# A change to a kernel

A Trainium2 kernel in Tile. Each change is traced through the code before it is run; then its result is given, and at the end why.

## The inputs

From the reference program:

~~~python
D_MODEL = 1024
BATCH = 1
SEQ = 256
DEPTH = 2
CTX_LEN = 256
GRID_W = 64
N_MOD = 9
EPS = 1e-6
FFN_RESIDUAL = 0.5
D_FF = 2816
HEAD_DIM = 64
ROPE_PAIRS = HEAD_DIM // 4
ROPE_THETA = 10000.0
BLOCK = 128
A_HEADS = 8
A_KV = 2
WINDOW = 128
B_HEADS = 8
B_KV = 2
C_HEADS = 4
C_HEAD_DIM = 128
C_CONV = 5
MLSTM_CHUNK = 64
F_BIAS_LO = 3.0
F_BIAS_HI = 6.0
A_WIDTH = A_HEADS * HEAD_DIM
A_KV_WIDTH = A_KV * HEAD_DIM
B_WIDTH = B_HEADS * HEAD_DIM
B_KV_WIDTH = B_KV * HEAD_DIM
C_WIDTH = C_HEADS * C_HEAD_DIM
BRANCH_WIDTH = 512
N_BRANCH = 3
IN_SIZES = (A_WIDTH, A_KV_WIDTH, A_KV_WIDTH, B_WIDTH, B_KV_WIDTH, B_KV_WIDTH, C_WIDTH, C_WIDTH, C_WIDTH, C_WIDTH, 4 * C_HEADS, N_BRANCH * D_MODEL)
IN_WIDTH = sum(IN_SIZES)
kernel_name = 'hybrid_diffusion_trunk'
_drawn_inputs = setup_inputs
def setup_inputs(seed: int = 0) -> dict:
    key = jax.random.key(seed)
    ks = jax.random.split(key, 20)
    f32 = jnp.float32
    def nrm(k, shape, scale):
        return jax.random.normal(k, shape, f32) * scale
    L = DEPTH
    i_bias = nrm(ks[15], (L, 2, C_HEADS), 0.1)
    f_bias = jnp.linspace(F_BIAS_LO, F_BIAS_HI, C_HEADS, dtype=f32) + nrm(ks[16], (L, 2, C_HEADS), 0.1)
    return {
        'x': nrm(ks[0], (BATCH, SEQ, D_MODEL), 1.0),
        'c': nrm(ks[1], (BATCH, D_MODEL), 1.0),
        'ctx': nrm(ks[2], (BATCH, CTX_LEN, D_MODEL), 1.0),
        'c_ctx': nrm(ks[3], (D_MODEL,), 1.0),
        'w_ada': nrm(ks[4], (L, D_MODEL, N_MOD * D_MODEL), 0.5 * D_MODEL ** -0.5),
        'b_ada': nrm(ks[5], (L, N_MOD * D_MODEL), 0.01),
        'norm_g': 1.0 + nrm(ks[6], (L, 6, D_MODEL), 0.02),
        'ffn_w_gate': nrm(ks[7], (L, 2, D_MODEL, D_FF), D_MODEL ** -0.5),
        'ffn_w_up': nrm(ks[8], (L, 2, D_MODEL, D_FF), D_MODEL ** -0.5),
        'ffn_w_down': nrm(ks[9], (L, 2, D_FF, D_MODEL), D_FF ** -0.5),
        'w_in': nrm(ks[10], (L, D_MODEL, IN_WIDTH), D_MODEL ** -0.5),
        'attn_sink': nrm(ks[11], (L, A_HEADS), 0.5),
        'qk_norm_g': 1.0 + nrm(ks[12], (L, 2, HEAD_DIM), 0.02),
        'conv_w': nrm(ks[13], (L, C_CONV, 2 * C_WIDTH), C_CONV ** -0.5),
        'conv_b': nrm(ks[14], (L, 2 * C_WIDTH), 0.01),
        'mlstm_gate_b': jnp.stack([i_bias, f_bias], axis=2).reshape(L, 4 * C_HEADS),
        'mlstm_norm_g': 1.0 + nrm(ks[17], (L, C_WIDTH), 0.02),
        'w_branch': nrm(ks[18], (L, N_BRANCH, BRANCH_WIDTH, D_MODEL), BRANCH_WIDTH ** -0.5),
        'w_out': nrm(ks[19], (L, D_MODEL, D_MODEL), D_MODEL ** -0.5),
    }
def setup_inputs(seed=0):
    import zlib
    import numpy as np
    out = dict(_drawn_inputs(seed))
    spreads = {}
    factors = {'norm_g': 3.604,
     'attn_sink': 8.0,
     'qk_norm_g': 8.0,
     'conv_b': 50.845,
     'mlstm_norm_g': 7.449}
    for name, (base, spread) in spreads.items():
        noise = np.random.default_rng([zlib.crc32(name.encode()), seed]).standard_normal(out[name].shape)
        drawn = base * np.exp(spread * noise) if base else spread * noise
        out[name] = __import__('jax').numpy.asarray(drawn.astype(out[name].dtype))
    for name, factor in factors.items():
        out[name] = (out[name] * factor).astype(out[name].dtype)
    return out
~~~

## The kernel

This version passes the check below. Parts that the changes do not touch are left out, as marked.

~~~python
import math
from contextlib import ExitStack, nullcontext
import numpy as np
import concourse.bass as bass
import concourse.tile as tile
from concourse import mybir
from concourse._compat import with_exitstack
F32 = mybir.dt.float32
F32R = mybir.dt.float32r
BF16 = mybir.dt.bfloat16
I32 = mybir.dt.int32
AF = mybir.ActivationFunctionType
ALU = mybir.AluOpType
AX = mybir.AxisListType
P = 128
# ... lines 16 to 26 left out
C_QA, C_KA, C_VA, C_QB, C_KB, C_VB, C_QM, C_KM, C_VM, C_OM, C_GM, C_GL = (
# ... lines 28 to 32 left out
PAIRS = [(i, j) for i in range(4) for j in range(i + 1)]
PAIR_IX = {p: n for n, p in enumerate(PAIRS)}
N_SLOT = 13
SLOT = 2064
URGENT = 400
N_RAW = 4
N_HI = 5
LA_DMA = 3
N_T512 = 8
ATT_LAG = 2
TURN = 2
# ... lines 44 to 51 stand in the diff
LA_CVT = 2
LA_END = 1
PRE = 4
HELD = 2
class Builder:
    def __init__(self, ctx, tc, a):
        self.tc, self.nc, self.a = tc, tc.nc, a
        pool = lambda name, bufs, **kw: ctx.enter_context(tc.tile_pool(name=name, bufs=bufs, **kw))
# ... lines 60 to 65 left out
        self.pp = pool("psum", 8, space=bass.MemoryType.PSUM)
# ... lines 67 to 73 left out
    def psum(self):
        return self.pp.tile([P, 512], F32, tag="ps", name=self.nm("ps"))
    def slot(self, shape, dt=F32):
        return self.sp.tile(shape, dt, tag="slot", name=self.nm("slot"))
# ... lines 78 to 87 left out
    def unit_src(self, key):
# ... lines 89 to 108 left out
        if kind == "fm":
            _, l, j = key
            return a["w_fm"][l, j], (NK, P), True
        if kind == "br":
            _, l, n, jp = key
            return a["w_br"][l, n, jp], (4, 256), True
        if kind == "out":
            _, l, n, ks = key
            src = a["w_out"][l, ks[0] * P:(ks[-1] + 1) * P, n * 512:(n + 1) * 512]
            return src.rearrange("(k p) c -> p k c", p=P), (len(ks), 512), True
        if kind == "pre":
            _, n, jp, w = key
            return self.pre[n][jp][:, :2 * w].rearrange("p (a b) -> p a b", a=2), (2, w), False
        raise KeyError(key)
    def dma_unit(self, key):
        src, shape, split = self.unit_src(key)
        n = int(np.prod(shape))
        if key[0] == "ada0":
            raw = self.slot([P, *shape])
            for q in range(2):
                self.nc.sync.dma_start(raw[:, q], src[:, q])
            return raw, shape, split
# ... lines 131 to 145 left out
    def run_tasks(self, tasks):
        keys = [k for t in tasks for k in t[0]]
        raws, ready = {}, {}
        nd = ncv = pos = 0
        for ks, fn, *rest in tasks:
            use = pos + len(ks)
            want = min(len(keys), use + (rest[0] if rest else LA_CVT))
            while ncv < want:
                while nd <= ncv:
                    raws[nd] = self.dma_unit(keys[nd])
                    nd += 1
                ready[ncv] = self.cvt_unit(raws.pop(ncv))
                ncv += 1
            while nd < min(len(keys), ncv + LA_DMA):
                raws[nd] = self.dma_unit(keys[nd])
                nd += 1
            fn([ready.pop(i) for i in range(pos, use)])
# ... lines 163 to 177 left out
    def rsqrt(self, ss, n, scale):
# ... lines 179 to 181 left out
        v.tensor_scalar(out=x, in0=ss, scalar1=-0.5 * scale, scalar2=-0.5 * EPS, op0=ALU.mult, op1=ALU.add)
        v.tensor_scalar(out=y.bitcast(I32), in0=x.bitcast(I32), scalar1=-0.5, scalar2=RSQRT_SEED,
                        op0=ALU.mult, op1=ALU.add)
        for _ in range(3):
# ... lines 186 to 190 left out
            v.scalar_tensor_tensor(out=y, in0=t, scalar=1.5, in1=y, op0=ALU.add, op1=ALU.mult)
        return y
    def consts(self):
        nc, a, cp = self.nc, self.a, self.cp
        def load(name, shape, src):
            t = cp.tile(shape, F32, name=name)
            nc.scalar.dma_start(t, src)
            return t
        self.sc = load("sc", [P, NK, 32], a["cT"])
        self.ident = load("ident", [P, P], a["ident"])
        self.X = [self.slot([P, 2, D]) for s in range(2)]
        self.qrow = self.dp.tile([32, P], F32, name="qrow")
        self.pre = [self.dp.tile([4, P, 2 * T], F32, name=f"pre{n}") for n in range(2)]
        self.spill = [self.dp.tile([P, 2, D], F32, name=f"spill{s}") for s in range(2)]
        nc.scalar.activation(out=self.sc, in_=self.sc, func=AF.Silu)
        self.load_x(0, nc.scalar)
        self.ada_consts(0)
    def load_x(self, s, eng):
        eng.dma_start(self.X[s], self.a[("x", "ctx")[s]].rearrange("(b p) d -> p b d", p=P))
    def more_consts(self):
        nc, a, cp = self.nc, self.a, self.cp
        def load(name, shape, src):
# ... lines 213 to 223 left out
        nc.vector.tensor_copy(self.identr, self.ident)
# ... lines 225 to 228 left out
    def load_layer(self, name, shape, src, bufs=1):
# ... lines 230 to 232 left out
    def ada_consts(self, l):
        lp = self.lp
        self.L[l] = dict(
# ... lines 236 to 239 left out
            G=[self.dp.tile([2, D], F32, name=f"gate{l}{k}") for k in range(3)])
# ... lines 241 to 265 left out
    def ada_first(self, h):
        nc, v = self.nc, self.nc.vector
        st = {}
        def mk(k):
            def fn(units):
                if k == 0:
                    st["ps"] = self.psum()
                ps = st["ps"]
                for q in range(2):
                    for m in range(2):
                        r = 64 * q + 32 * m
                        nc.tensor.matmul(ps[r:r + 32, :], self.sc[:, k + q, :], units[0][:, q, m, :],
                                         start=(k == 0), stop=(k == NK - 2), skip_group_check=True)
                if k < NK - 2:
                    return
                src = self.ada_turn(self.ada_row(ps)).rearrange("p (i q m r) -> p q m i r", i=4, q=2, m=2)
                M = self.L[0]
                halves = lambda t: t[:, 0:4].rearrange("p (m h) i -> p h m i", h=2)[:, h]
                for s in range(2):
                    o = halves(M["modT"][:, :, :, s])
                    v.tensor_tensor(out=o, in0=src[:, 0, :, :, s], in1=halves(M["bT"]), op=ALU.add)
                    v.tensor_tensor(out=o, in0=src[:, 1, :, :, s], in1=o, op=ALU.add)
                    v.scalar_tensor_tensor(out=M["A"][:, 0, 4 * h:4 * h + 4, s], in0=M["modT"][:, 2 + h, :, s], scalar=1.0,
                                           in1=M["ngT"][:, 0, 4 * h:4 * h + 4], op0=ALU.add, op1=ALU.mult)
            return fn
        return [([("ada0", h, k)], mk(k), 0 if h else LA_CVT) for k in range(0, NK, 2)]
    def ada_tasks(self, l, ms):
        nc, v = self.nc, self.nc.vector
        out, due = [], []
        def block(m):
            st = {}
            def product(k):
                def fn(units):
# ... lines 299 to 302 left out
                    for s in range(2):
                        c, acc = self.sc[:, k, s:s + 1], st["acc"][s]
                        if k == 0:
                            v.tensor_scalar(out=acc, in0=units[0], scalar1=c, scalar2=None, op0=ALU.mult)
                        else:
                            v.scalar_tensor_tensor(out=acc, in0=units[0], scalar=c, in1=acc, op0=ALU.mult, op1=ALU.add)
                return fn
            def reduce(_):
                ps = st["ps"] = self.psum()
# ... lines 312 to 325 left out
        for m in ms:
            products, ends = block(m)
            for k, fn in enumerate(products):
                out.append(([("ada", l, m, k)], fn))
                if k in (1, PUT) and due:
                    out.append(([], due.pop(0)))
            due = ends
        return out + [([], fn) for fn in due]
    def ada_row(self, ps):
        row = self.t512()
        self.copy(row, ps)
        return row
    def ada_turn(self, row):
        pt = self.psum()
        for i in range(4):
            self.nc.tensor.transpose(pt[:, i * P:(i + 1) * P], row[:, i * P:(i + 1) * P], self.ident)
        return pt
    def ada_put(self, l, m, src):
# ... lines 344 to 346 left out
        v.tensor_tensor(out=M["modT"][:, sl], in0=src, in1=M["bT"][:, sl, :].unsqueeze(3).to_broadcast([P, 2, 4, 2]),
                        op=ALU.add)
        if m % 3 == 1:
# ... lines 350 to 352 left out
            for s in range(2):
                v.scalar_tensor_tensor(out=A[:, :, :, s], in0=M["modT"][:, sl, :, s], scalar=1.0,
                                       in1=ng, op0=ALU.add, op1=ALU.mult)
    def ada_gate(self, l, k, ps):
        nc, v = self.nc, self.nc.vector
        row, b, g = (self.t512() for _ in range(3))
        half = lambda x, j: x[j * 512:(j + 1) * 512].partition_broadcast(1)
        for j in range(2):
            for s in range(2):
# ... lines 362 to 365 left out
                v.tensor_tensor(out=o, in0=ps[r:r + 1, :], in1=b[r:r + 1, :], op=ALU.add)
# ... lines 367 to 369 left out
    def gate_task(self, l, k, streams):
        def fn(_):
            G = self.slot([P, 2, D])
# ... lines 373 to 376 left out
    def prenorm_stat(self, tbs, st):
# ... lines 378 to 384 left out
        for q, tb in enumerate(tbs):
# ... lines 386 to 390 left out
    def prenorm(self, l, k, s, st, c2s=range(4)):
        nc = self.nc
        M = self.L[l]
        if "hi" not in st:
            st["hi"] = [self.slot([P, 4, T], F32R) for _ in range(2)]
            st["lo"] = [self.slot([P, 4, T], F32R) for _ in range(2)]
        xn = [st["xn"][2 * s + b] for b in range(2)]
        for c2 in c2s:
            pt = self.psum()
            for ci in range(2):
                c = 2 * c2 + ci
                for b in range(2):
                    o = ci * 256 + b * P
                    nc.tensor.transpose(pt[:, o:o + P], xn[b][:, c * P:(c + 1) * P], self.ident)
            h = self.t512()
            for ci in range(2):
# ... lines 407 to 410 left out
                if ci == 0 and (s == 0 or c2 % 2):
                    nc.vector.tensor_scalar(out=o, in0=p, scalar1=sc, scalar2=sh, op0=ALU.mult, op1=ALU.add)
# ... lines 413 to 419 left out
    def y_half(self, st, tb, n):
        s = tb // 2
        Y = st.setdefault("Y", {})
        if s not in Y:
            Y[s] = self.slot([P, 2, D])
        return Y[s][:, tb % 2, n * 512:(n + 1) * 512]
    def post_evac(self, st, ps, tb, n, add):
        y = self.y_half(st, tb, n)
        if add:
            self.nc.vector.tensor_tensor(out=y, in0=ps, in1=y, op=ALU.add)
        else:
            self.copy(y, ps)
    def post(self, st, ps, tbs, n, add):
        for tb in tbs:
            self.post_evac(st, ps[tb], tb, n, add)
    def closing(self, st, streams, add, keys, mm, done, turn):
        ds = {}
        ga, gb = ([0, 1], [2, 3]) if len(streams) > 1 else ([0], [1])
        def post(tbs, n, last):
            with self.urgent():
                if add:
                    for tb in tbs:
                        self.post_evac(st, ds[tb, n], tb, n, add)
                self.post_half(st, tbs, n, last, None if add else ds)
# ... lines 444 to 446 left out
        def run(tbs, n, i, u):
            for tb in tbs:
                if (tb, n) not in ds:
                    ds[tb, n] = self.psum()
                mm(ds[tb, n], tb, i, u)
        def one(tbs, i):
            def fn(units):
                if i == nu - TURN and tbs is gb and len(streams) > 1:
                    turn()
                run(tbs, 0, i, units[0])
                if i == nu - 1:
                    post(tbs, 0, tbs is gb)
                    if tbs is gb and len(streams) == 1:
                        turn()
            return ([keys[0][i]], fn)
        def both(units):
            for g in (ga, gb):
                for i, u in enumerate(units):
                    run(g, 1, i, u)
                post(g, 1, g is ga)
        nu = len(keys[0])
        out = [one(ga, i) for i in range(nu)] + [(keys[1], both)]
        la = lambda i: [max(LA_END, min(LA_CVT, nu - 1 - i))] if len(streams) == 1 else []
        return out + [(*one(gb, i), *la(i)) for i in range(nu)]
    def urgent(self, yes=True):
        return self.tc.high_priority(offset=URGENT) if yes else nullcontext()
    def post_half(self, st, tbs, n, last, ds):
# ... lines 474 to 477 left out
        src = [ds[tb, n] if ds else self.y_half(st, tb, n) for tb in tbs]
        for q in range(len(tbs)):
            nc.scalar.activation(out=self.t512(), in_=src[q], func=AF.Square, accum_out=st[key][:, n, q:q + 1])
        for q, tb in enumerate(tbs):
            nc.vector.tensor_tensor(out=self.y_half(st, tb, n), in0=src[q], in1=self.Gt[tb // 2][:, n * 512:(n + 1) * 512],
                                    op=ALU.mult)
    def post_finish(self, st, tbs):
# ... lines 485 to 489 left out
        for q, tb in enumerate(tbs):
            x = self.X[tb // 2][:, tb % 2, :]
            v.scalar_tensor_tensor(out=x, in0=st["Y"][tb // 2][:, tb % 2, :], scalar=r[:, q:q + 1], in1=x,
                                   op0=ALU.mult, op1=ALU.add)
    def ffn_tasks(self, l, i, k, streams, st, pre, done, turn, halves=None, rest=None):
        nc = self.nc
        W = 256 * len(streams)
# ... lines 497 to 499 left out
        for part, nf in enumerate(FF_PARTS):
            hs = {}
            final = part == len(FF_PARTS) - 1
            def open_hidden(hs):
                if "hi" not in hs:
                    hs["hi"] = [self.slot([P, 4, W], F32R) for _ in range(2)]
                    hs["lo"] = [self.slot([P, 4, W], F32R) for _ in range(2)]
# ... lines 507 to 510 left out
            def act(hs, f, w, ps):
                if w == 0:
                    hs["sg"] = self.t512()
                    nc.scalar.activation(out=hs["sg"][:, :W], in_=ps[:, :W], func=AF.Silu)
                    return
                hid = hs.pop("sg")
                nc.vector.tensor_tensor(out=hid[:, :W], in0=ps[:, :W], in1=hid[:, :W], op=ALU.mult)
                self.split(hs["hi"][f // 4][:, f % 4, :], hs["lo"][f // 4][:, f % 4, :], hid[:, :W])
            def gu(f, w, hs=hs):
                def fn(units):
                    open_hidden(hs)
                    ps = self.psum()
                    mms(ps, units[0], 0, W)
                    act(hs, f, w, ps)
                return fn
            def early(units, hs=hs):
                open_hidden(hs)
                pss = [self.psum() for _ in units]
                for s in streams:
                    if s:
                        pre(s)
                    for n, u in enumerate(units):
                        mms(pss[n], u, 256 * s, 256 * s + 256)
                for n in range(len(units)):
                    act(hs, n // 2, n % 2, pss[n])
            def early_half(h, s, n, hs=hs):
                def fn(units):
                    if s == n == h == 0:
                        open_hidden(hs)
                        hs["early"] = []
                    if n == 0:
                        pre(s, range(2 * h, 2 * h + 2))
                    if s == h == 0:
                        hs["early"].append((units[0], self.psum()))
                    u, ps = hs["early"][n]
# ... lines 546 to 549 left out
            first = 0
            if part == 0 and len(streams) > 1:
                first = FIRST if halves else N_HI
                keys = [("gu", l, i, q // 2, q % 2) for q in range(first)]
                if halves:
                    out += [([keys[n]], early_half(0, 0, n)) for n in range(first)]
                    out.insert(AT, ([], rest))
                    out += weave([([], early_half(0, 1, n), 0) for n in range(first)], halves)
                    out += [([], early_half(1, s, n), 0) for s in range(2) for n in range(first)]
                else:
                    out.append((keys, early))
            for q in range(first, 2 * nf):
# ... lines 562 to 565 left out
            if final:
                keys = [[("down", l, i, n, tuple(f0 + f for f in fs)) for fs in groups] for n in range(2)]
                def mm(ps, tb, ui, u, hs=hs, groups=groups, nf=nf):
                    o = (tb - tbs[0]) * P
                    for x, f in enumerate(groups[ui]):
                        lh, ll = hs["hi"][f // 4][:, f % 4, o:o + P], hs["lo"][f // 4][:, f % 4, o:o + P]
                        self.mm3(ps, lh, ll, u[0][:, x, :], u[1][:, x, :], f == 0, f == nf - 1)
                out += self.closing(st, streams, part > 0, keys, mm, done, turn)
                continue
            for n in range(2):
                ds = {}
                def down(fs, part=part, nf=nf, n=n, hs=hs, ds=ds):
                    def fn(units):
                        u = units[0]
                        if fs[0] == 0:
                            ds["ps"] = {tb: self.psum() for tb in tbs}
                        for tb in tbs:
                            o = (tb - tbs[0]) * P
                            for x, f in enumerate(fs):
# ... lines 585 to 593 left out
    def tok_tasks(self, l, name, n, kper, tbs, ms, evac):
        ds = {}
        out = []
        ngroups = NK // kper
        def mk(gi):
            ks = tuple(range(gi * kper, (gi + 1) * kper))
            def fn(units, only=None, later=None):
                u = units[0]
                for tb in only or tbs:
                    if gi == 0:
                        ds[tb] = self.psum()
                    for x, k in enumerate(ks):
                        lh = ms["hi"][k // 4][:, k % 4, tb * P:(tb + 1) * P]
                        ll = ms["lo"][k // 4][:, k % 4, tb * P:(tb + 1) * P]
                        self.mm3(ds[tb][:, :n], lh, ll, u[0][:, x, :], u[1][:, x, :], k == 0, k == NK - 1)
                    if gi == ngroups - 1:
                        if later is None:
                            evac(tb, ds[tb][:, :n])
                        else:
                            later.append((evac, tb, ds[tb][:, :n]))
            return ([("tok", l, name, ks, n)], fn)
        return [mk(g) for g in range(ngroups)]
    def by_stream(self, tasks, pre):
        def fn(units):
            later = []
            for u, (_, t) in zip(units, tasks):
                t([u], [0, 1], later)
            pre(1)
            for evac, tb, ps in later:
                evac(tb, ps)
            for u, (_, t) in zip(units, tasks):
                t([u], [2, 3])
        return [([k for ks, _ in tasks for k in ks], fn)]
    def rope(self, dst, src, nh, tb, cos, sin, out=None):
# ... lines 628 to 637 left out
        v.tensor_tensor(out=dst if out is None else out, in0=dst, in1=t, op=ALU.add)
    def q_rows(self, q, src, tb, branch, ss):
# ... lines 640 to 649 left out
        nc.vector.tensor_reduce(out=ss, in_=sq.rearrange("p (h d) -> p h d", d=64), axis=AX.X, op=ALU.add)
# ... lines 651 to 659 left out
    def q_cols(self, Q, q, tb):
        nc = self.nc
        pt = self.psum()
        for c in range(4):
            nc.tensor.transpose(pt[:, c * P:(c + 1) * P], q[:, c * P:(c + 1) * P], self.ident)
# ... lines 665 to 670 left out
    def k_rows(self, R):
# ... lines 672 to 677 left out
        nc.vector.tensor_reduce(out=ss[:, :8], in_=sq.rearrange("p b (h d) -> p (b h) d", d=64), axis=AX.X, op=ALU.add)
# ... lines 679 to 692 left out
    def k_cols(self, R):
        nc = self.nc
        k = R.pop("krows")
        R["K"] = []
        for x in range(2):
            K = self.slot([P, 4, T], F32R)
            pt = self.psum()
            for tb in range(4):
                nc.tensor.transpose(pt[:, tb * P:(tb + 1) * P], k[:, tb, x, :], self.ident)
# ... lines 702 to 708 left out
    def mixer_tasks(self, l, need_ctx, ms, pre, done, turn):
        nc = self.nc
        st = {}
        qs = [0, 1] if need_ctx else [0]
        qtb = [2 * s + b for s in qs for b in range(2)]
        W = 256 * len(qs)
        out = [([], lambda _: self.mixer_consts(l))]
        R = {}
# ... lines 717 to 720 left out
        def vv(tb, ps):
            if "gm" not in R:
                R["gm"] = self.lp.tile([P, 4, 16], F32, tag="gm", name=self.nm("gm"))
                R["V"] = self.slot([P, 4, 4, P], F32R)
# ... lines 725 to 727 left out
        def qq(x):
            def f(tb, ps):
                if f"qr{x}" not in R:
                    R[f"qr{x}"] = self.slot([P, 4, T])
# ... lines 732 to 735 left out
        def qcols(x):
            def fn(_):
                R[f"q{x}"] = [self.slot([P, 4, T], F32R) for _ in range(2)]
                if x == 1:
                    n = 8 * len(qtb)
                    r = self.rsqrt(R["qss"].rearrange("p b h -> p (b h)")[:, :n], n, 1.0 / 64)
                    R["qsc"] = self.lp.tile([P, 2, 32], F32, tag="qsc", name=self.nm("qsc"))
                    for q, f in enumerate((ATT_SCALE, -ATT_SCALE)):
                        nc.vector.tensor_scalar(out=R["qsc"][:, q, :n], in0=r, scalar1=f, scalar2=None, op0=ALU.mult)
                for tb in qtb:
                    self.q_cols(R[f"q{x}"], R[f"qr{x}"][:, tb, :], tb)
                R.pop(f"qr{x}")
            return [([], fn)]
        def spill(_):
            for s in qs:
                nc.sync.dma_start(self.spill[s], self.X[s])
            self.X = [None, None]
        def unspill(_):
            for s in qs:
                self.X[s] = self.slot([P, 2, D])
                nc.sync.dma_start(self.X[s], self.spill[s])
        def vm(tb, ps):
            if "vm" not in R:
                R["vm"] = self.slot([P, 4, 4, 129])
                nc.vector.memset(R["vm"][:, :, :, 128:129], 1.0)
            self.copy(R["vm"][:, tb, :, 0:128], ps.rearrange("p (h d) -> p h d", h=4))
        def om(tb, ps):
            g = self.t512()
            nc.scalar.activation(out=g, in_=ps, func=AF.Sigmoid)
            R.setdefault("yr", {})[tb] = self.mlstm_readout(R, tb, g)
        def put_y2(_):
            for tb in qtb:
                self.put_y(R, tb, R["yr"].pop(tb))
        one = lambda f: [([], lambda _: f(R))]
        vt = self.tok_tasks(l, "vvg", 272, 2, range(4), ms, vv)
# ... lines 771 to 777 stand in the diff
        vm_ = self.tok_tasks(l, "vm", 512, 2, range(4), ms, vm)
        if need_ctx:
            out += self.by_stream(qa + vt[:1], pre)
        else:
# ... lines 782 to 799 stand in the diff
        keys = [[("out", l, n, ks) for ks in groups] for n in range(2)]
        def mm(ps, tb, ui, u):
            for x, k in enumerate(groups[ui]):
                lh = R["uhi"][k // 4][:, k % 4, tb * P:(tb + 1) * P]
                ll = R["ulo"][k // 4][:, k % 4, tb * P:(tb + 1) * P]
                self.mm3(ps, lh, ll, u[0][:, x, :], u[1][:, x, :], k == 0, k == NK - 1)
        return out + self.closing(st, qs, False, keys, mm, done, turn)
    def conv_task(self, l, c, ms, R, need_ctx):
        nc = self.nc
        W = 512 if (need_ctx or c >= 4) else 256
        def fn(units):
            u = units[0]
            if f"cv{c // 4}" not in R:
                R[f"cv{c // 4}"] = self.slot([P, 4, T])
            ps = self.psum()
            for k in range(NK):
                self.mm3(ps[:, :W], u[0][:, k, :], u[1][:, k, :], ms["hi"][k // 4][:, k % 4, :W],
                         ms["lo"][k // 4][:, k % 4, :W], k == 0, k == NK - 1)
            o = R[f"cv{c // 4}"][:, c % 4, :W].rearrange("p (s t) -> p s t", t=256)
            x = ps[:, :W].rearrange("p (s t) -> p s t", t=256)
            nc.scalar.activation(out=o, in_=x, func=AF.Identity, scale=self.convw[:, c, 2:3], bias=self.convb[:, c:c + 1])
            for d in (-2, -1, 1, 2):
                a, b = max(0, -d), 256 - max(0, d)
                nc.vector.scalar_tensor_tensor(out=o[:, :, a:b], in0=x[:, :, a + d:b + d], scalar=self.convw[:, c, 2 + d:3 + d],
                                               in1=o[:, :, a:b], op0=ALU.mult, op1=ALU.add)
        return ([("fm", l, c)], fn)
    def silu_task(self, R, need_ctx):
        nc = self.nc
        def fn(_):
            for g in range(2):
                W = 512 if (need_ctx or g == 1) else 256
                for h in range(2):
                    t = R[f"cv{g}"][:, 2 * h:2 * h + 2, :W]
                    nc.scalar.activation(out=t, in_=t, func=AF.Silu)
        return [([], fn)]
    def put_y(self, R, tb, y):
        nc = self.nc
        if "yh2" not in R:
            R["yh2"] = self.slot([P, 4, T], F32R)
            R["yl2"] = self.slot([P, 4, T], F32R)
        pt = self.psum()
        for c in range(4):
            nc.tensor.transpose(pt[:, c * P:(c + 1) * P], y[:, c * P:(c + 1) * P], self.ident)
# ... lines 843 to 847 left out
    def attn_steps(self, qtb, R):
        nc, v = self.nc, self.nc.vector
        items = [(x, tb, s, p) for x in range(2) for tb in qtb for s in range(2) for p in range(2)]
        blk, E, ET = {}, {}, {}
        def score(i):
# ... lines 853 to 865 left out
            for e in range(2):
                c = 2 * p + e
                ps = self.psum()
# ... lines 869 to 889 left out
            if x == 0:
                t = self.small()[:, :2]
                v.tensor_tensor(out=t, in0=self.sink[:, two], in1=nm[:, two], op=ALU.add)
                nc.scalar.activation(out=t, in_=t, func=AF.Exp)
                v.tensor_tensor(out=sm[:, two], in0=sm[:, two], in1=t, op=ALU.add)
# ... lines 895 to 900 left out
        def trans(i):
# ... lines 902 to 904 left out
            e = E.pop(i)
            for j in range(nkb // 2):
                pt = self.psum()
                for n in range(4):
                    kb = 2 * j + n // 2
                    nc.tensor.transpose(pt[:, n * P:(n + 1) * P], e[n % 2][:, kb * P:(kb + 1) * P], self.ident)
# ... lines 911 to 913 left out
        def pv(i):
            x, tb, s, p = items[i]
            nkb = 4 if tb < 2 else 2
            if p == 0:
                blk[x, tb]["O"] = self.psum()
            O = blk[x, tb]["O"]
            hi, lo = ET.pop(i)
# ... lines 921 to 929 left out
            if f"y{x}" not in R:
                R[f"y{x}"] = self.slot([P, 4, T])
# ... lines 932 to 934 left out
            for e in range(2):
                v.tensor_tensor(out=R[f"y{x}"][64 * e:64 * e + 64, 2 * s:2 * s + 2, tb * P:(tb + 1) * P],
                                in0=c4(O[0:64, :])[:, :, e, :], in1=c4(t[0:64, :])[:, :, e, :], op=ALU.add)
        n = len(items)
        steps = []
        def mk(i):
            def fn(_):
                if i < n:
                    score(i)
                if 0 <= i - ATT_LAG < n:
                    trans(i - ATT_LAG)
                if 0 <= i - ATT_LAG - 1 < n:
                    pv(i - ATT_LAG - 1)
            return ([], fn)
        for i in range(n + ATT_LAG + 1):
            steps.append(mk(i))
        return steps
    def mgate_steps(self, R):
        nc, v = self.nc, self.nc.vector
        def logsig(_):
            g = self.small3([P, 4, 16], "gat")
            v.tensor_tensor(out=g, in0=R["gm"], in1=self.gateb.unsqueeze(1).to_broadcast([P, 4, 16]), op=ALU.add)
# ... lines 957 to 960 left out
            v.tensor_scalar(out=s, in0=e, scalar1=2.0, scalar2=None, op0=ALU.add)
# ... lines 962 to 965 left out
            for q in (15, 13, 11, 9, 7, 5, 3):
                v.scalar_tensor_tensor(out=pl, in0=pl, scalar=1.0 / q, in1=z, op0=ALU.add, op1=ALU.mult)
            v.scalar_tensor_tensor(out=pl, in0=pl, scalar=1.0, in1=s, op0=ALU.add, op1=ALU.mult)
            v.tensor_scalar(out=pl, in0=pl, scalar1=2.0, scalar2=None, op0=ALU.mult)
            v.scalar_tensor_tensor(out=pl, in0=f, scalar=0.0, in1=pl, op0=ALU.min, op1=ALU.subtract)
            gz = self.small3([P, 4, 4, 8], "gz")
            v.memset(gz, 0.0)
            for dr in range(2):
                v.tensor_copy(gz[:, :, dr, 4 * dr:4 * dr + 4], g[:, :, 4 * dr:4 * dr + 4])
                v.tensor_copy(gz[:, :, 2 + dr, 4 * dr:4 * dr + 4], pl[:, :, 4 * dr:4 * dr + 4])
# ... lines 976 to 982 stand in the diff
                    o = ps[:8, b * P:(b + 1) * P]
# ... lines 984 to 997 stand in the diff
                o = KR[:, 4 + PAIR_IX[i, j], :]
# ... lines 999 to 1013 stand in the diff
            nc.tensor.matmul(ps2[:, :144], self.anti, Z.rearrange("p q r -> p (q r)"), start=True, stop=True)
            ZN = self.lp.tile([P, 18, 8], F32, tag="ZN", name=self.nm("ZN"))
            v.tensor_copy(ZN[:, :, 0:4], Z[:, :, 0:4])
            v.tensor_copy(ZN[:, :, 4:8], ps2[:, :144].rearrange("p (q r) -> p q r", r=8)[:, :, 4:8])
            em = self.lp.tile([P, 4, 8], F32, tag="em", name=self.nm("em"))
            nc.scalar.activation(out=em, in_=ZN[:, 14:18, :], func=AF.Exp, scale=-1.0)
            R["ZN"], R["em"] = ZN, em
            pt = self.psum()
            nc.tensor.transpose(pt[:32, :P], ZN[:, 0:4, :].rearrange("p b r -> p (b r)"), self.ident)
# ... lines 1023 to 1029 stand in the diff
        nc, v = self.nc, self.nc.vector
        def load(_):
            R["qb"] = []
            src = self.qrow.rearrange("(b d h) t -> h b d t", b=4, d=2)
            for g in range(2):
                R["qb"].append(self.slot([P, 2, 4, 2, P]))
                for h in range(2):
                    nc.scalar.dma_start(R["qb"][g][:, h], src[2 * g + h].partition_broadcast(P))
        items = [(s, h) for h in range(4) for s in qs]
# ... lines 1039 to 1042 left out
        def scores(i):
# ... lines 1044 to 1048 left out
            for n, j in enumerate(js):
                if n % 2 == 0:
                    C["S"].append(self.psum())
                nc.tensor.matmul(C["S"][n // 2][:, (n % 2) * 256:(n % 2) * 256 + 256], R["cv1"][:, h, j * P:(j + 1) * P],
                                 R["cv0"][:, h, s * 256:s * 256 + 256], start=True, stop=True)
            C["W"] = []
            for dr in range(2):
                pairs = [(b, j) for b in range(2) for j in jset(dr, 2 * s + b)]
                Wt = self.t1024([P, len(pairs), P])
                for n, (b, j) in enumerate(pairs):
                    tb = 2 * s + b
                    src = R["qb"][h // 2][:, h % 2, BLK[dr][tb], dr, :]
                    if j == tb:
                        v.tensor_tensor(out=Wt[:, n, :], in0=src, in1=self.maskr[:, 2 * dr, :].bitcast(F32), op=ALU.add)
                        src = Wt[:, n, :]
                    px = 4 + PAIR_IX[BLK[dr][tb], BLK[dr][j]]
# ... lines 1065 to 1070 left out
                C["W"].append((pairs, Wt))
        def nums(i):
            s, h = items[i]
            C = ctxs.pop(i)
            for b in range(2):
                tb = 2 * s + b
                ps = self.psum()
                for dr in range(2):
                    pairs, Wt = C["W"][dr]
                    mine = [(n, j) for n, (bb, j) in enumerate(pairs) if bb == b]
                    for q, (n, j) in enumerate(mine):
# ... lines 1082 to 1093 left out
                v.scalar_tensor_tensor(out=hm, in0=ps[:, 129:129 + P], scalar=r[:, 1:2], in1=hm, op0=ALU.mult, op1=ALU.add)
        n = len(items)
        def mk(i):
            def fn(_):
                if i < n:
                    scores(i)
                if i >= 1:
                    nums(i - 1)
            return ([], fn)
        return [([], load)] + [mk(i) for i in range(n + 1)]
    def mlstm_readout(self, R, tb, gate):
# ... lines 1105 to 1109 left out
        v.tensor_reduce(out=ss[:, :4], in_=junk, axis=AX.X, op=ALU.add)
        r = self.rsqrt(ss[:, :4], 4, 1.0 / P)
        for h in range(4):
            sl = slice(h * P, (h + 1) * P)
            v.scalar_tensor_tensor(out=y[:, sl], in0=hm[:, h, :], scalar=r[:, h:h + 1], in1=gate[:, sl],
                                   op0=ALU.mult, op1=ALU.mult)
        return y
    def split_y(self, R, n, W):
        def fn(_):
            y = R.pop(f"y{n}")
            R[f"yh{n}"] = self.slot([P, 4, T], F32R)
            R[f"yl{n}"] = self.slot([P, 4, T], F32R)
            for h in range(2):
# ... lines 1123 to 1129 stand in the diff
        def gate(u):
            pg = self.psum()
            for k in range(NK):
                self.mm3(pg[:, :W], u[0][:, k, :], u[1][:, k, :], ms["hi"][k // 4][:, k % 4, :W],
                         ms["lo"][k // 4][:, k % 4, :W], k == 0, k == NK - 1)
            return pg[:, :W]
        def ahead(j):
            def fn(units):
                if j % 2 == 0:
                    st["pre"] = self.wp.tile([P, 2 * W], F32, tag="raw", name=self.nm("pre"), bufs=N_RAW)
                nc.scalar.activation(out=st["pre"][:, (j % 2) * W:(j % 2) * W + W], in_=gate(units[0]), func=AF.Copy)
                if j % 2:
                    nc.scalar.dma_start(self.pre[n][j // 2][:, :2 * W], st.pop("pre"))
            return ([("fm", l, 8 + 8 * n + j)], fn)
        def held(j):
            def fn(units):
                st[j] = gate(units[0])
            return ([("fm", l, 8 + 8 * n + j)], fn)
        def mk(j):
            def fn(units):
                if n == 0 and j == 0:
                    R["u"] = [self.slot([P, 4, W]) for _ in range(2)]
                if n == 2 and j % 4 == 0:
# ... lines 1153 to 1160 stand in the diff
                    pg = st["g"][:, j % 2, :]
                g = self.t512()[:, :W]
                nc.scalar.activation(out=g, in_=pg, func=AF.Sigmoid)
                if j % 2 == 0:
                    st["br"] = units.pop(0)
                bu = st["br"]
                pz = self.psum()
                c0 = (j % 2) * P
                for k in range(4):
                    self.mm3(pz[:, :W], bu[0][:, k, c0:c0 + P], bu[1][:, k, c0:c0 + P], R[f"yh{n}"][:, k, :W],
                             R[f"yl{n}"][:, k, :W], k == 0, k == 3)
                u = R["u"][j // 4][:, j % 4, :]
                if n == 0:
                    v.tensor_tensor(out=u, in0=pz[:, :W], in1=g, op=ALU.mult)
                else:
                    v.tensor_tensor(out=g, in0=pz[:, :W], in1=g, op=ALU.mult)
# ... lines 1177 to 1191 stand in the diff
    for i, t in enumerate(a[head:head + n]):
        out.append(t)
        want = (i + 1) * len(b) // n
        out += b[q:want]
        q = want
    return out + a[head + n:]
@with_exitstack
def kernel_body(ctx: ExitStack, tc: tile.TileContext, a: dict, out: bass.AP):
    B = Builder(ctx, tc, a)
# ... lines 1201 to 1206 left out
    def pre(n):
# ... lines 1208 to 1216 left out
    def turn(n):
        return (lambda: pre(n + 1)(0)) if n < 5 else (lambda: None)
    B.consts()
    first = B.ada_first(0), B.ada_first(1)
# ... lines 1221 to 1224 left out
    tasks = first[0][:1] + [([], lambda _: stat(0))] + first[0][1:AX_]
    tasks += [([], lambda _: B.load_x(1, nc.sync))] + first[0][AX_:]
    for n, (kind, l, k) in enumerate(subs):
        if kind == "mix":
            tasks += B.mixer_tasks(l, l == 0, states[n], pre(n), done(n), turn(n))
            continue
        sub = B.ffn_tasks(l, k // 2, k, streams(n), states[n], pre(n), done(n), turn(n), first[1] if n == 0 else None, rest)
        head = 4 if n else 4 + 1 + 3 * FIRST + len(first[1])
        side = []
        if k == 0:
            side = B.ada_tasks(l, range(2, 9))
        elif l == 0:
            side = B.ada_tasks(1, range(2))
        tasks += weave(sub, side, head, 12)
    B.run_tasks(tasks)
_OUT_SHAPE = (256, 1024)
def _layout(inp):
# ... lines 1242 to 1260 left out
    qcols = np.concatenate([np.arange(h * 64, h * 64 + 64) for h in order])
    a["w_qa"] = c(w[:, :, C_QA + qcols])
    a["w_qb"] = c(w[:, :, C_QB + qcols])
# ... lines 1264 to 1268 left out
    fm = np.concatenate([w[:, :, C_QM:C_QM + 1024], w[:, :, C_GL:C_GL + 3072]], axis=2)
    a["w_fm"] = c(fm.reshape(2, NK, P, 32, P).transpose(0, 3, 2, 1, 4))
# ... lines 1271 to 1278 left out
    a["ident"] = np.eye(P, dtype=np.float32)
# ... lines 1280 to 1307 left out
~~~

## The check

Each version is built for the chip and then run in the instruction-level simulator with its race detector on. The run must end, and the outputs must be finite and agree with the reference within bounds. A version can fail by a data race, a semaphore race, a deadlock, NaN or inf, wrong values, a read of memory that it has not written, or a refusal by the build. The simulator fills memory that was never written with NaN and refuses most reads of bytes that still belong to an earlier tile. Tile gives a tile its slot at its first write; tiles of one tag take their slots in the order in which the code first writes them, while other ready work may be reordered; a deadlock over slots is found when the kernel is built.

## Change 1, to the kernel above

~~~diff
--- before.py
+++ after.py
@@ -44,8 +44,6 @@
 FIRST = 5
 AT = 3
 QC = 1
-VA, VB = 1, 2
-VL = 1, 1, 2
 PUT = 5
 AX_ = 3
 QB = 4
@@ -771,7 +769,7 @@
         qa = self.tok_tasks(l, "qa", 512, 2, qtb, ms, qq(0))
         qb = self.tok_tasks(l, "qb", 512, 2, qtb, ms, qq(1))
         conv = [self.conv_task(l, c, ms, R, need_ctx) for c in range(8)]
-        pre_, mrg = zip(*[self.merge_tasks(l, n, ms, R, qs) for n in range(3)])
+        pre_, mrg = zip(*[self.merge_tasks(l, n, ms, R, qs, m) for n, m in enumerate((8, 8 if need_ctx else PRE, HELD))])
         att = self.attn_steps(qtb, R)
         gates = self.mgate_steps(R)
         kk_ = self.tok_tasks(l, "kk", 256, 4, range(4), ms, kk)
@@ -782,18 +780,22 @@
             out += qa + qb[:QB] + [([], lambda _: pre(1))] + vt[:1]
             qb = qb[QB:]
         out += kk_ + [([], spill)] + one(self.k_rows) + vt[1:]
-        nv, va, vb = (0, VA, VB) if need_ctx else VL
-        out += vm_[:nv] + one(self.k_cols) + qcols(0) + qb[:QC]
+        out += vm_[:0 if need_ctx else 1] + one(self.k_cols) + qcols(0) + qb[:QC]
         qb = qb[QC:]
-        side = gates[:1] + qb[:1] + gates[1:2] + qb[1:] + vm_[nv:va] + gates[2:] + vm_[va:vb] + qcols(1) + vm_[vb:]
+        if need_ctx:
+            side = [t for p in zip(gates, qb) for t in p] + gates[3:4] + vm_[:1] + gates[4:] + vm_[1:2] + qcols(1) + vm_[2:]
+            side, with_conv, with_mem = weave(side, pre_[0]), pre_[1][:PRE], pre_[1][PRE:]
+        else:
+            side = [t for p in zip(gates, vm_[1:]) for t in p] + gates[3:4] + qcols(1) + gates[4:]
+            side, with_conv, with_mem = weave(side, pre_[0][:PRE]), pre_[0][PRE:], pre_[1]
         na = 4 * len(qtb)
-        out += weave(att[:na], weave(side, pre_[0])) + weave(att[na:], weave(conv, pre_[1][:PRE]))
+        out += weave(att[:na], side) + weave(att[na:], weave(conv, with_conv))
         out += self.silu_task(R, need_ctx)
         mem = self.mlstm_steps(R, qs)
-        out += mem[:1] + self.split_y(R, 0, W) + weave(weave(mrg[0], pre_[1][PRE:]), mem[1:])
+        out += mem[:1] + self.split_y(R, 0, W) + weave(weave(mrg[0], with_mem), mem[1:])
         out += self.split_y(R, 1, W)
-        out += weave(self.tok_tasks(l, "om", 512, 2, qtb, ms, om), mrg[1][:2])
-        out += mrg[1][2:] + pre_[2] + [([], put_y2)]
+        out += weave(mrg[1][:PRE], self.tok_tasks(l, "om", 512, 2, qtb, ms, om))
+        out += mrg[1][PRE:6] + pre_[2][:1] + mrg[1][6:7] + [([], put_y2)] + mrg[1][7:] + pre_[2][1:]
         out += mrg[2]
         out += self.gate_task(l, 1, qs) + [([], unspill)]
         groups = [(2 * g, 2 * g + 1) for g in range(4)]
@@ -976,7 +978,8 @@
             R["gz"] = gz
         def rows(_):
             gz = R["gz"]
-            RW = self.slot([8, 4, 512])
+            R["RK"] = self.slot([P, SLOT])
+            RW = R["RK"][0:8, :2048].rearrange("p (q t) -> p q t", q=4)
             for q in range(2):
                 ps = self.psum()
                 for b in range(4):
@@ -984,14 +987,20 @@
                     nc.tensor.matmul(o, gz[:, SEQ_TB[0][b], 2 * q, :], self.ident, start=True, stop=False)
                     nc.tensor.matmul(o, gz[:, SEQ_TB[1][b], 2 * q + 1, :], self.anti, start=False, stop=True)
                 v.tensor_copy(RW[:, q, :], ps[:8, :])
-            b_r, m_r = RW[:, 2, :], RW[:, 3, :]
-            i_r, f_r = RW[:, 0, :], RW[:, 1, :]
+        def parts():
+            RK = R["RK"]
+            RW = RK[0:8, :2048].rearrange("p (q t) -> p q t", q=4)
+            return RK[32:40, :1792].rearrange("p (q t) -> p q t", q=14), RK[32:40, 1792:1796], [RW[:, q, :] for q in range(4)]
+        def scans(_):
+            _, _, (i_r, f_r, b_r, m_r) = parts()
             for b in range(4):
                 sl = slice(b * P, (b + 1) * P)
                 v.tensor_tensor_scan(out=b_r[:, sl], data0=self.ones[:8].to_broadcast([8, P]), data1=f_r[:, sl],
                                      initial=0.0, op0=ALU.mult, op1=ALU.add)
             v.tensor_tensor_scan(out=m_r, data0=f_r, data1=i_r, initial=0.0, op0=ALU.add, op1=ALU.max)
-            KR = self.slot([8, 14, P])
+        def decays(_):
+            KR, ends, (i_r, f_r, b_r, m_r) = parts()
+            v.tensor_copy(ends, b_r.rearrange("p (b t) -> p b t", b=4)[:, :, P - 1])
             v.tensor_tensor(out=KR[:, 0:4, :], in0=b_r.rearrange("p (b t) -> p b t", b=4),
                             in1=m_r.rearrange("p (b t) -> p b t", b=4), op=ALU.subtract)
             for (i, j) in PAIRS:
@@ -999,15 +1008,16 @@
                 if i == j:
                     v.tensor_tensor(out=o, in0=i_r[:, i * P:(i + 1) * P], in1=b_r[:, i * P:(i + 1) * P], op=ALU.subtract)
                 else:
-                    v.tensor_scalar(out=o, in0=KR[:, 4 + PAIR_IX[i - 1, j], :], scalar1=b_r[:, i * P - 1:i * P],
+                    v.tensor_scalar(out=o, in0=KR[:, 4 + PAIR_IX[i - 1, j], :], scalar1=ends[:, i - 1:i],
                                     scalar2=None, op0=ALU.add)
-            R["KR"], R["m_r"] = KR, m_r
         def cols(_):
-            KR, m_r = R.pop("KR"), R.pop("m_r")
+            KR, _, (_, _, _, m_r) = parts()
+            R.pop("RK")
             ps = self.psum()
             for q in range(18):
                 src = KR[:, q, :] if q < 14 else m_r[:, (q - 14) * P:(q - 13) * P]
-                nc.tensor.transpose(ps[:, q * 8:(q + 1) * 8], src, self.ident[:8, :8])
+                r = 32 if q < 14 else 0
+                nc.tensor.transpose(ps[:, q * 8:(q + 1) * 8], src, self.ident[r:r + 8, r:r + 8])
             Z = self.lp.tile([P, 18, 8], F32, tag="Z", name=self.nm("Z"))
             v.tensor_copy(Z, ps[:, :144].rearrange("p (q r) -> p q r", r=8))
             ps2 = self.psum()
@@ -1023,7 +1033,7 @@
             rows_ = self.t512([32, P])
             v.tensor_copy(rows_, pt[:32, :P])
             nc.scalar.dma_start(self.qrow, rows_)
-        return [([], logsig), ([], rows), ([], cols)]
+        return [([], logsig), ([], rows), ([], scans), ([], decays), ([], cols)]
     def small3(self, shape, tag):
         return self.lp.tile(shape, F32, tag="s3" + tag, name=self.nm("s3"))
     def mlstm_steps(self, R, qs):
@@ -1123,7 +1133,7 @@
                 sl = (slice(None), slice(2 * h, 2 * h + 2), slice(0, W))
                 self.split(R[f"yh{n}"][sl], R[f"yl{n}"][sl], y[sl])
         return [([], fn)]
-    def merge_tasks(self, l, n, ms, R, qs):
+    def merge_tasks(self, l, n, ms, R, qs, early):
         nc, v = self.nc, self.nc.vector
         W = 256 * len(qs)
         st = {}
@@ -1153,8 +1163,10 @@
                     R.setdefault("uhi", []).append(self.slot([P, 4, W], F32R))
                     R.setdefault("ulo", []).append(self.slot([P, 4, W], F32R))
                 units = list(units)
-                if n == 2:
-                    pg = gate(units.pop(0)) if j >= HELD else st.pop(j)
+                if j >= early:
+                    pg = gate(units.pop(0))
+                elif n == 2:
+                    pg = st.pop(j)
                 else:
                     if j % 2 == 0:
                         st["g"] = units.pop(0).rearrange("p (a b) -> p a b", a=2)
@@ -1177,15 +1189,14 @@
                     v.tensor_tensor(out=u, in0=u, in1=g, op=ALU.add)
                 if n == 2:
                     self.split(R["uhi"][j // 4][:, j % 4, :], R["ulo"][j // 4][:, j % 4, :], u)
-            if n == 2:
-                keys = [("fm", l, 8 + 8 * n + j)] if j >= HELD else []
+            if j >= early:
+                keys = [("fm", l, 8 + 8 * n + j)]
             else:
-                keys = [("pre", n, j // 2, W)] if j % 2 == 0 else []
+                keys = [("pre", n, j // 2, W)] if n < 2 and j % 2 == 0 else []
             if j % 2 == 0:
                 keys.append(("br", l, n, j // 2))
             return (keys, fn)
-        first = [held(j) for j in range(HELD)] if n == 2 else [ahead(j) for j in range(8)]
-        return first, [mk(j) for j in range(8)]
+        return [(held if n == 2 else ahead)(j) for j in range(early)], [mk(j) for j in range(8)]
 def weave(a, b, head=0, tail=0):
     n = len(a) - head - tail
     out, q = list(a[:head]), 0
~~~

### Trace

1. The hunks in order.
   - Constants `VA`, `VB`, `VL` go.
   - `merge_tasks` gets `early`: 8 for n=0, 8 or `PRE`=4 for n=1, `HELD`=2 for n=2.
   - The weaving in `mixer_tasks` changes: `side`, `with_conv`, `with_mem`, and the order of `om`, `mrg[1]`, `pre_[2]`, `put_y2`. It touches the order of tag "slot" (13), tag "ps" (8 banks), DRAM `self.pre`.
   - `rows` puts `RW` at partitions 0-7 and `KR` at 32-39 of one slot `RK`; it is split into `rows`, `scans`, `decays`, with a new `ends` copy.
   - `cols` transposes from partitions 32 and 0.
   - The gate list grows from 3 to 5 entries.
   - `mk` in `merge_tasks` chooses its keys and `pg` by `j >= early`.

2. Task counts. `tok_tasks` with kper=2 gives 4 tasks. With `need_ctx`, `qb[:QC]` leaves 3 of `qb`; `zip(gates, qb)` makes 3 pairs (logsig, rows, scans), then `gates[3:4]` and `gates[4:]`, with vm as 1+1+2. Without it, `qb[:QB]` has taken all 4, one vm has run, and `zip(gates, vm_[1:])` uses the other 3, followed by decays, qcols(1), cols. `mrg[1]` is cut 4 + 2 + 1 + 1. Nothing is lost or repeated.

3. `RK` layout. `RW` takes 4×512 = 2048 columns of 2064; `KR` takes 14×128 = 1792 and `ends` columns 1792-1795. Partitions 0-7 and 32-39 are disjoint. `rows` writes q=0,1; `scans` writes b_r and m_r; `decays` writes `ends` and `KR`. Every read in `cols` follows a write. Does a VectorE instruction mix quadrants in its inputs? The subtractions read only partitions 0-7; the `tensor_scalar` reads `KR` and `ends`, both from 32. The `ends` copy exists for that. The Trainium skill's VectorE page concerns unequal input starts, so these close. Column `[i*P-1]` equals `ends[:, i-1]`: i=1 gives b_r[127], block 0's last column. The value is the same.

4. `cols` on TensorE. For q<14 the operand starts at partition 32 and the identity slice is `[32:40, 32:40]`, an 8×8 identity; for q≥14 both start at 0. The operands match. All 18 outputs lie in one `ps` tile, one bank, 128 partitions. q=13 works in row tile 32 and q=14 in row tile 0, back to back. The skill's PSUM page says that different row tiles writing one bank × quadrant at once collide, and nothing in `cols` separates q=13 from q=14; two TensorE writes have only queue order. This stays open as a possible bank conflict. Whether the two overlap, and whether the simulator models it, is not shown.

5. Slots without context, where `qcols(1)` now precedes `cols`. Live before it: ms 4, K 2, V 1, q0 2, y0 1, qr1 1, vm 1, RK 1 = 13. q1 needs 2 more. Does this lock? The readers of qr1 in `q_cols` are transposes into PSUM, two tiles for tb 0 and 1, which need no q1 slot; when both have run, qr1 is free. `cols` reads RK by transposes into a later PSUM tile and does not depend on q1, so RK can be freed as other ready work. Then 11 + 2 = 13. With context `cols` comes before `qcols(1)`: 4+2+1+2+1+1 = 11, plus 2 = 13, and vm is written after qr1 ends. No cycle follows from the printed lines.

6. `mk` keys against pops. For n=1, l=1, j=4: keys fm, br; `units.pop(0)` takes fm for `gate`, then `pop(0)` takes br. For j=5: fm only, and `st["br"]` is kept. For n=2, j=0: br only, with `st.pop(0)` from `held`. For n=1, j=2: pre, br. For j<4 in l=1 `pre` pairs 0 and 1 are read, and `ahead(1)` and `ahead(3)` write them. The shapes and counts agree.

7. Is each DRAM `pre` pair written, in code order, before `dma_unit` reads it? `run_tasks` issues loads before calling `fn`: it converts up to `use + LA_CVT` and loads up to `ncv + LA_DMA`. With 2 and 3, the loads reach 5 keys past the current task's own keys. Tile draws dependencies in traced order, so a load traced before the store sees the old content.

8. Layer 1, `need_ctx` false. `with_mem = pre_[1]` has 4 entries. `weave(mrg[0], with_mem)` has n=8 and want=(i+1)*4//8: `ahead(0)` comes after mrg0[1], `ahead(1)` after mrg0[3], `ahead(2)` after mrg0[5], `ahead(3)` after mrg0[7], the very end. The outer weave adds keyless `mem` tasks; `split_y` is keyless.

9. Let `ahead(3)`'s single fm key be index K. What follows is `weave(mrg[1][:PRE], om)`: m0, om0, m1, om1, m2, and so on.
   - m0: ("pre",1,0,256) at K+1, br at K+2.
   - om0: K+3.
   - m1: no keys.
   - om1: K+4.
   - m2: ("pre",1,1,256) at K+5.

   At `ahead(3)`: use=K+1, want=K+3, so ncv becomes K+3; then `while nd < min(len(keys), ncv + LA_DMA)` runs to nd=K+6. K+5 is therefore loaded, before `fn(...)` is called. Only inside that call does `nc.scalar.dma_start(self.pre[n][j // 2][:, :2 * W], st.pop("pre"))` store pre[1][1]. The load is traced first, so the store becomes a write-after-read behind it.

10. What does that load return? `self.pre` is allocated once in `consts`. Layer 0 used early=8 for n=1 with W=512 and wrote columns 0-1023 of every pair. The layer 1 load takes columns 0-511 of pre[1][1]: the layer 0 gate pre-activations for j=2. These bytes are written and finite, and the order is enforced, so there is neither a race nor an unwritten read. m2 and m3 of branch 1 in layer 1 apply `Sigmoid` to another layer's gates, two of eight 128-feature chunks of `u`, which reach the output through w_out.

11. Remaining pairs. pre[1][0] in layer 1 is stored by `ahead(1)`; mrg0[4], mrg0[6] and two fm keys keep K+1 more than five keys away. Layer 0: the last `ahead(7)` stores pre[1][3], whose key lies beyond m2, past K+6; pre[1][2] comes from `ahead(5)`, well before. For n=0 in layer 1, `ahead(7)` runs with conv, and pre[0][3] is at mrg0[6], after pre00, br, fm, pre01, br, fm, pre02, br and fm. These hold.

12. Weighing. The early load of step 9 is fixed by trace order on every schedule: finite but wrong gates in layer 1. The row-tile conflict of step 4 is met earlier but is only possible. The forecast is finite outputs that differ from the reference.

Verdict before the run: it gives wrong values (chance of passing: 6 in 100).

### Result

The version failed with a data race.

~~~text
PsumBankConflict: PSUM bank conflict (core 0): PE WRITE(ps_792_4639) and the earlier PE WRITE(ps_792_4639) both use PSUM bank 6, partitions 0-31, and nothing orders them: the earlier instruction is PE instruction #2586 and engine PE is only synchronized with PE instructions through #2536. PSUM collision: two Tensor Engine matmuls from different row tiles (stationary operands at SBUF partitions 32 and 0, tiling mode 32x128) write the same PSUM bank quadrant (partitions 0-127 and 0-127) without ordering. The PE array runs different row tiles of one tiling mode concurrently; on trn2 this is NRT error 1004 (PSUM_COLLISION) at 4 or more fp32 columns per matmul and silently wrong sums at 1-2 columns.
Prior Instruction I-4653 :  PE Matmult out=[dt.float32@ps_792_4639_set+104:[[512, 128], [1, 8]]] in=[dt.float32@ident_77_set+4128:[[128, 8], [1, 8]], dt.float32@slot_676_4072_set+67712:[[2064, 8], [1, 128]]] start_tensor_calc=True stop_tensor_calc=True is_transpose=True tile_size=(32, 128) tile_position=(32, 0) 
Current Instruction I-4654 :  PE Matmult out=[dt.float32@ps_792_4639_set+112:[[512, 128], [1, 8]]] in=[dt.float32@ident_77_set:[[128, 8], [1, 8]], dt.float32@slot_676_4072_set+1536:[[2064, 8], [1, 128]]] start_tensor_calc=True stop_tensor_calc=True is_transpose=True tile_size=(32, 128) tile_position=(0, 0) 
~~~

## Trying a fix

Step 4 found it: I-4653 is `cols`' transpose for q=13 (row tile 32, byte 104=13*4*2), I-4654 that for q=14 (row tile 0, byte 112), both in `ps_792_4639`, bank 6. Here each row tile gets its own bank. Step 9's early load of pre[1][1] is mended too.

~~~diff
--- before.py
+++ after.py
@@ -795,5 +795,5 @@
         out += mem[:1] + self.split_y(R, 0, W) + weave(weave(mrg[0], with_mem), mem[1:])
         out += self.split_y(R, 1, W)
-        out += weave(mrg[1][:PRE], self.tok_tasks(l, "om", 512, 2, qtb, ms, om))
+        out += weave(self.tok_tasks(l, "om", 512, 2, qtb, ms, om), mrg[1][:PRE])
         out += mrg[1][PRE:6] + pre_[2][:1] + mrg[1][6:7] + [([], put_y2)] + mrg[1][7:] + pre_[2][1:]
         out += mrg[2]
@@ -1014,11 +1014,12 @@
             KR, _, (_, _, _, m_r) = parts()
             R.pop("RK")
-            ps = self.psum()
+            ps = [self.psum() for _ in range(2)]
             for q in range(18):
                 src = KR[:, q, :] if q < 14 else m_r[:, (q - 14) * P:(q - 13) * P]
                 r = 32 if q < 14 else 0
-                nc.tensor.transpose(ps[:, q * 8:(q + 1) * 8], src, self.ident[r:r + 8, r:r + 8])
+                nc.tensor.transpose(ps[q // 14][:, q * 8:(q + 1) * 8], src, self.ident[r:r + 8, r:r + 8])
             Z = self.lp.tile([P, 18, 8], F32, tag="Z", name=self.nm("Z"))
-            v.tensor_copy(Z, ps[:, :144].rearrange("p (q r) -> p q r", r=8))
+            v.tensor_copy(Z[:, :14], ps[0][:, :112].rearrange("p (q r) -> p q r", r=8))
+            v.tensor_copy(Z[:, 14:], ps[1][:, 112:144].rearrange("p (q r) -> p q r", r=8))
             ps2 = self.psum()
             nc.tensor.matmul(ps2[:, :144], self.anti, Z.rearrange("p q r -> p (q r)"), start=True, stop=True)
~~~

Two live PSUM tiles never share a bank, so row tiles 32 and 0 write apart; the second bank is held only until its copy. With om0 first, the pre[1][1] key moves from K+5 to K+6, while loads traced before the store of `ahead(3)` stop at K+5. The margin is one key. The swap exchanges neighbouring tasks and keeps their counts; a slot deadlock from the new order, or a fault that the race hid, remains possible but less likely than a pass. Chance of passing: 85 in 100.

The patched version passed the check.

The pass confirms the patched version as a whole in the simulator; it was not run on a chip. "byte 104" and "byte 112" are wrong: the offsets count fp32 elements, so 104 = 13·8 and 112 = 14·8. The separate tiles cure the conflict and cost one more PSUM bank until its copy. The swap also reorders layer 0, which did not need it. No run tested the swap alone, so its need rests on the key count.

## Why change 1 failed

The deciding rule is in the message and in the Trainium skill's PSUM page: different row tiles of one tiling mode must not write one bank × quadrant at once, and software must order them. Queue order on PE is not enough.

Before the change `KR` was its own `self.slot([8, 14, P])` and the identity was `ident[:8, :8]`. Every operand started at partition 0, so there was one row tile.

A chip can meet the fault too: each write is 8 fp32 columns wide, and the page measured error 1004 at four or more for such writes in flight together.

The trace in hindsight. Step 4 found the exact pair, q=13 and q=14, but left it open: "Whether the two overlap, and whether the simulator models it, is not shown". It assumed that overlap had to be proved. The printed code already decided it: one `ps`, `r` switching from 32 to 0, and no wait between the two. The check prints that the race detector is on, and the PSUM page says that software must order different row tiles.

Step 12 then wrongly ranked this below the `pre` load as "only possible", although no line of `cols` orders the pair.

Steps 7 to 10 recount correctly, but no run showed that stale read: the race ended the check first, and the patched version no longer has it. With `om` first, the keys after K are om0, ("pre",1,0,256), br, om1, om2, ("pre",1,1,256). The last is K+6, one beyond the loads that are traced before the store in `ahead(3)`.

To carry over. When a change moves a matmul or transpose operand to another start partition (0, 32, 64, 96), check whether writes from different row tiles now reach one PSUM bank in the same 32-partition quadrant. A PSUM tile of its own for each row tile avoids it, as in the patch.
